# A change to a kernel

A Trainium2 kernel in Tile. Each change is traced through the code before it is run; then its result is given, and at the end why.

## The inputs

From the reference program:

~~~python
D_MODEL = 2048
BATCH = 1
SEQ = 256
DEPTH = 1
CHUNK = 64
D_MIX = D_MODEL
A_WIDTH = D_MIX // 4
A_HEAD_DIM = 128
A_HEADS = A_WIDTH // A_HEAD_DIM
A_BLOCK = 128
B_WIDTH = D_MIX // 4
POOL_WINDOWS = (2, 4, 8, 16)
POOL_GROUPS = len(POOL_WINDOWS)
B_GROUP = B_WIDTH // POOL_GROUPS
C_WIDTH = D_MIX - A_WIDTH - B_WIDTH
C_HEAD_DIM = 128
C_HEADS = C_WIDTH // C_HEAD_DIM
Q_BLOCK = 128
N_IN = 2 * A_WIDTH + B_WIDTH + 3 * C_WIDTH + C_HEADS
SPLITS = (A_WIDTH, 2 * A_WIDTH, 2 * A_WIDTH + B_WIDTH,
          2 * A_WIDTH + B_WIDTH + C_WIDTH, 2 * A_WIDTH + B_WIDTH + 2 * C_WIDTH,
          2 * A_WIDTH + B_WIDTH + 3 * C_WIDTH)
N_EXPERTS = 16
N_GROUPS = 4
EXPERTS_PER_GROUP = N_EXPERTS // N_GROUPS
TOPK_GROUP = 1
TOP_K = 2
D_EXPERT = D_MODEL // 2
MOE_BLOCK = 128
EPS = 1e-6
kernel_name = 'hybrid_gmlp_pool_fox_moe_encoder'
_drawn_inputs = setup_inputs
def setup_inputs(seed: int = 0) -> dict:
    key = jax.random.key(seed)
    ks = jax.random.split(key, 24)
    f32 = jnp.float32
    L, D = DEPTH, D_MODEL
    def nrm(k, shape, scale):
        return jax.random.normal(k, shape, f32) * scale
    return {
        'x': nrm(ks[0], (BATCH, SEQ, D), 1.0),
        'c': nrm(ks[1], (BATCH, D), 1.0),
        'w_ada': nrm(ks[2], (L, D, 6 * D), 0.5 * D ** -0.5),
        'b_ada': nrm(ks[3], (L, 6 * D), 0.02),
        'g_mix': 1.0 + nrm(ks[4], (L, D), 0.02),
        'g_ffn': 1.0 + nrm(ks[5], (L, D), 0.02),
        'w_in': nrm(ks[6], (L, D, N_IN), D ** -0.5),
        'a_ws': nrm(ks[7], (L, A_HEADS, A_BLOCK, A_BLOCK), 0.5 * A_BLOCK ** -0.5),
        'a_bs': 1.0 + nrm(ks[8], (L, A_HEADS, A_BLOCK), 0.02),
        'a_vg': 1.0 + nrm(ks[9], (L, A_HEADS, A_HEAD_DIM), 0.02),
        'b_w': nrm(ks[10], (L, POOL_GROUPS, B_GROUP, B_GROUP), B_GROUP ** -0.5),
        'b_scale': 1.0 + nrm(ks[11], (L, B_WIDTH), 0.02),
        'c_qg': 1.0 + nrm(ks[12], (L, C_HEAD_DIM), 0.02),
        'c_kg': 1.0 + nrm(ks[13], (L, C_HEAD_DIM), 0.02),
        'c_bf': jnp.linspace(0.0, 5.0, C_HEADS, dtype=f32)[None, :] + nrm(ks[14], (L, C_HEADS), 0.1),
        'w_out': nrm(ks[15], (L, D_MIX, D), D_MIX ** -0.5),
        'w_router': nrm(ks[16], (D, N_EXPERTS), D ** -0.5),
        'b_router': nrm(ks[17], (N_EXPERTS,), 0.01),
        'e_gate': nrm(ks[18], (L, N_EXPERTS, D, D_EXPERT), D ** -0.5),
        'e_up': nrm(ks[19], (L, N_EXPERTS, D, D_EXPERT), D ** -0.5),
        'e_down': nrm(ks[20], (L, N_EXPERTS, D_EXPERT, D), D_EXPERT ** -0.5),
    }
def setup_inputs(seed=0):
    import zlib
    import numpy as np
    out = dict(_drawn_inputs(seed))
    spreads = {}
    factors = {'g_mix': 7.895,
     'a_bs': 22.892,
     'a_vg': 48.471,
     'b_scale': 16.396,
     'c_qg': 64.0,
     'c_kg': 16.547,
     'g_ffn': 8.0,
     'b_router': 8.0}
    for name, (base, spread) in spreads.items():
        noise = np.random.default_rng([zlib.crc32(name.encode()), seed]).standard_normal(out[name].shape)
        drawn = base * np.exp(spread * noise) if base else spread * noise
        out[name] = __import__('jax').numpy.asarray(drawn.astype(out[name].dtype))
    for name, factor in factors.items():
        out[name] = (out[name] * factor).astype(out[name].dtype)
    return out
~~~

## The kernel

This version passes the check below. Parts that the changes do not touch are left out, as marked.

~~~python
from collections import deque
from contextlib import ExitStack
import numpy as np
import concourse.bass as bass
import concourse.bacc as bacc
import concourse.tile as tile
from concourse import mybir
from concourse.bass import ds
from concourse.bass_utils import run_bass_kernel_spmd
F32 = mybir.dt.float32
F32R = mybir.dt.float32r
I32 = mybir.dt.int32
PSUM = bass.MemoryType.PSUM
AF = mybir.ActivationFunctionType
OP = mybir.AluOpType
AX = mybir.AxisListType
SP = mybir.EngineType.SP
DVE = mybir.EngineType.DVE
T, D, FE, NE = 256, 2048, 1024, 16
KD = D // 128
N_IN = 4616
EPS = 1e-6
BIG = 4096.0
NEG = -1e30
ZU, ZV, ZP, ZQ, ZK, ZA, NZ = 0, 512, 1024, 1536, 2560, 3584, 4608
PRM = {}
_o = 0
for _n, _w in (("c", 16), ("bcol", 64), ("gmix", 16), ("gffn", 16), ("wfz", 128), ("bs", 4), ("bscale", 4), ("qg", 1),
               ("kg", 1), ("bf", 8), ("br", 16),
               ("wr", 256), ("vg", 512), ("wsT", 512), ("bw", 512)):
    PRM[_n] = (_o, _w)
    _o += _w
NPRM = _o
PRM_SMALL = PRM["wr"][0]
CAPS = [128] * 3 + [64] * 6 + [32] * 6 + [0]
ORDER = [9, 0, 3, 10, 1, 4, 11, 2, 5, 12, 6, 7, 13, 8, 14]
RING = 6
LOOK = 2
LOOK_ALL = 2
RING_MORE = 3
RING_LAST = 3
CHUNKS = [(0, 2), (2, 2), (4, 4), (8, 4), (12, 4)]
PLAN = [["n", "n", "n", "n0", "1h"], ["nn", "nn", "nn", "nn0", "1h"]] + \
    [["n", "n", "nm", "nn", "n", "n", "n0", "m", "1h"]] * 2
LAST = ["mwm", "mwm", "mwm", "mwam", "amwam", "mmwamm", "ammamm", "ammamgmx", "ammvamm", "ammsammpammtmm"]
G2 = [0, 1, 1, 1]
G2_LAST = (0, 0)
NG2 = 4
GAB = 2
RINGW = 2048
WSPLIT, WSO = "GGGGG", "G"
G1_AHEAD = 0
NORM = "GG"
M1A, M1B, M2A, M2B, G1 = "PPVV", "PPPP", "PPPP", "PPPP", "PVVV"
def body(tc, x_d, prm_d, bg_d, wada_d, win_d, wout_d, eg_d, eu_d, ed_d, out_d):
    nc = tc.nc
    root = ExitStack()
    root.enter_context(tc.manual_schedule())
    def pool(name, bufs=1, side=None, space=None):
        s = ExitStack()
        kw = {} if space is None else {"space": space}
        p = s.enter_context(tc.tile_pool(name=name, bufs=bufs, side=side, **kw))
        return p, s
    cst, s_cst = pool("cst")
    ringp, s_ring = pool("ring")
    small, s_small = pool("small", 2)
    ring_tiles = deque(ringp.tile([128, RINGW], F32, name=f"ring{i}") for i in range(RING))
    def ring():
        ring_tiles.rotate(-1)
        return ring_tiles[-1]
    todo = deque()
    def run_first():
        f, x, _ = todo.popleft()
        f(x) if x is not None else f()
    def step(prep, run, split=False):
        todo.append((run, prep(), split))
        while sum(p for _, _, p in todo) > LOOK or sum(x is not None for _, x, _ in todo) > LOOK_ALL:
            run_first()
    def then(f):
        todo.append((f, None, False)) if todo else f()
    def flush():
        while todo:
            run_first()
    V, S, G, E = nc.vector, nc.scalar, nc.gpsimd, nc.tensor
    def mm(out, lhsT, rhs, start=True, stop=True):
        E.matmul(out, lhsT=lhsT, rhs=rhs, start=start, stop=stop, skip_group_check=True)
    def split(hi, lo, src, eng=None):
        S.copy(hi, src)
        (eng or V).tensor_tensor(lo, src, hi.bitcast(F32), op=OP.subtract)
    def mm3(P, xh, xl, wh, wl, start, stop):
        mm(P, xh, wh, start, False)
        mm(P, xl, wh, False, False)
        mm(P, xh, wl, False, stop)
    c1, s_c1 = pool("c1", 1, side="right")
    prm1 = cst.tile([128, PRM_SMALL], F32, name="prm1")
    nc.scalar.dma_start(prm1, prm_d[:, :PRM_SMALL])
    prm2 = c1.tile([128, NPRM - PRM_SMALL], F32, name="prm2")
    def par(n):
        o, w = PRM[n]
        return prm1[:, o:o + w] if o < PRM_SMALL else prm2[:, o - PRM_SMALL:o - PRM_SMALL + w]
    xa = cst.tile([128, 2, D], F32, name="xa")
    for h in range(2):
        nc.sync.dma_start(xa[:, h, :], x_d[128 * h:128 * h + 128, :])
    jp = c1.tile([128, 256], F32, name="jp")
    G.iota(jp, pattern=[[1, 256]], base=0, channel_multiplier=-1, allow_small_or_imprecise_dtypes=True)
    ident = cst.tile([128, 128], F32, name="ident")
    V.tensor_scalar(ident, jp[:, :128], 0.0, None, op0=OP.is_equal)
    tri = c1.tile([128, 256], F32, name="tri")
    V.tensor_scalar(tri, jp, 0.0, None, op0=OP.is_ge)
    stri = c1.tile([128, 128], F32, name="stri")
    V.tensor_scalar(stri, jp[:, :128], 0.0, None, op0=OP.is_gt)
    ones = c1.tile([128, 128], F32, name="ones")
    V.memset(ones, 1.0)
    sel = cst.tile([128, 128], F32, name="sel")
    V.memset(sel, 0.0)
    for j in range(4):
        V.memset(sel[32 * j:32 * j + 1, :], 1.0)
    sel8 = c1.tile([128, 8], F32, name="sel8")
    V.tensor_copy(sel8, ident[:, 0:8])
    for j in range(1, 4):
        V.tensor_tensor(sel8, sel8, ident[:, 32 * j:32 * j + 8], op=OP.add)
    maskb = c1.tile([128, 256], F32, name="maskb")
    V.memset(maskb[:, :128], 0.0)
    V.tensor_scalar(maskb[:, 128:], jp[:, :128], 0.0, NEG, op0=OP.is_gt, op1=OP.mult)
    psA, s_psA = pool("psA", 1, space=PSUM)
    psM, s_psM = pool("psM", 3, space=PSUM)
    psT, s_psT = pool("psT", 1, space=PSUM)
    accs = [psA.tile([128, 512], F32, name=f"ada{i}") for i in range(2)]
    for a in accs:
        V.memset(a, 0.0)
    lgp = psA.tile([128, 512], F32, name="lgp")
# ... lines 132 to 134 left out
    def pm():
        return psM.tile([128, 512], F32, name="pm")
    tbanks = deque(psT.tile([128, 512], F32, name=f"pt{i}") for i in range(2))
    def pt():
        tbanks.rotate(-1)
        return tbanks[-1]
    bgt = cst.tile([8, 512], F32, name="bgt")
    nc.scalar.dma_start(bgt, bg_d.rearrange("a (q n) -> (a q) n", n=512))
    cact = cst.tile([128, KD], F32, name="cact")
    S.activation(cact, par("c"), AF.Silu)
    def ada_load(sec, k0, nk, g):
        n = 128 * nk
        r = RINGW // n
        w = ring().rearrange("p (k n) -> p k n", n=n)
        nc.sync.dma_start(w, wada_d[128 * r * g:128 * r * (g + 1), sec * D + 128 * k0:sec * D + 128 * k0 + n]
                          .rearrange("(k p) n -> p k n", p=128))
        return w
    def ada_parts(sec, k0, nk, after, acc, bias=None):
        P = accs[acc]
        r = 16 // nk
        ng = KD // r
        def one(g):
            def prep():
                return ada_load(sec, k0, nk, g)
            def run(w):
                for j in range(r):
                    k, t = r * g + j, j % 4
                    mm(P[32 * t:32 * t + 1, :128 * nk], cact[:, k:k + 1], w[:, j, :], start=k < 4,
                       stop=k >= KD - 4 and (t > 0 or bias is None))
                if g == ng - 1 and bias is not None:
                    mm(P[0:1, :], ident[0:8, bias:bias + 1], bgt, start=False)
                if g == ng - 1:
                    after(P)
            return prep, run
        return [one(g) for g in range(ng)]
    def sum_parts(sec, k0, nk, after, eng, tile_of, bias=None):
# ... lines 171 to 173 left out
        def one(g):
            def prep():
                w = ada_load(sec, k0, nk, g)
                if g == 0:
                    buf.append(tile_of()[:, :128 * nk])
                return w
            def run(w):
# ... lines 181 to 188 left out
                if g == ng - 1:
                    if bias is not None:
                        eng.scalar_tensor_tensor(a[0:8, :], bgt, ident[0:8, bias:bias + 1], a[0:8, :],
                                                 op0=OP.mult, op1=OP.add)
                    after(a)
            return prep, run
        return [one(g) for g in range(ng)]
    def steps(parts):
        return [lambda p=p: step(*p) for p in parts]
    def rows(P, nk):
        r4 = wk.tile([128, 512], F32, name="r4")[:, :128 * nk]
        S.copy(r4, P[:, :128 * nk])
        return r4
    def cols(r4, s, nk):
        p = pt()
        for m in range(nk):
            mm(p[:, m:m + 1], r4[:, 128 * m:128 * m + 128], s[:, 0:1])
        return p
    mod = cst.tile([128, 4, KD], F32, name="mod")
    bcol = par("bcol").rearrange("p (a k) -> p a k", a=4)
    def shift(i, k0, nk, p):
        s = slice(k0, k0 + nk)
        V.tensor_tensor(mod[:, i, s], p[:, 0:nk], bcol[:, i, s], op=OP.add)
    def scale(i, k0, nk, p, gain):
        s = slice(k0, k0 + nk)
        V.tensor_tensor(mod[:, i, s], p[:, 0:nk], bcol[:, i, s], op=OP.add)
        V.scalar_tensor_tensor(mod[:, i, s], mod[:, i, s], 1.0, par(gain)[:, s], op0=OP.add, op1=OP.mult)
    def rsqrt(out, ss, n, shape, name):
        v = small.tile(shape, F32, name=name + "v")
        t = small.tile(shape, F32, name=name + "t")
        V.tensor_scalar(v, ss, 1.0 / n, EPS, op0=OP.mult, op1=OP.add)
        S.activation(out, v, AF.Ln)
        S.activation(out, out, AF.Exp, scale=-0.5)
        V.tensor_tensor(t, out, out, op=OP.mult)
        V.tensor_tensor(t, t, v, op=OP.mult)
        V.tensor_scalar(t, t, -0.5, 1.5, op0=OP.mult, op1=OP.add)
        V.tensor_tensor(out, out, t, op=OP.mult)
    pb, s_pb = pool("pb", 1, side="right")
    hTs = [pb.tile([128, 2, 4, T], F32R, name=f"hT{i}") for i in range(2)]
    ylo = pb.tile([128, KD, T], F32R, name="ylo")
    def yhi(k):
        return hTs[0][:, (k - 8) // 4, k % 4, :] if k >= 8 else hTs[1][:, k // 4, k % 4, :]
    hp, s_hp = pool("hp", LOOK + 1, side="right")
    pa, s_pa = pool("pa")
    z = pa.tile([128, 2, NZ], F32, name="z")
    band0 = pa.tile([128, 4, 256], F32, name="band0")
    band1 = pa.tile([128, 4, 128], F32, name="band1")
    wk, s_wk = pool("wk", 2)
    ssx = cst.tile([128, 2], F32, name="ssx")
    for h in range(2):
        S.activation(hTs[h].rearrange("p a k t -> p (a k t)"), xa[:, h, :], AF.Square, accum_out=ssx[:, h:h + 1])
    rsx = cst.tile([128, 2], F32, name="rsx")
    rsqrt(rsx, ssx, D, [128, 2], "rx")
    diag = pa.tile([128, 2, 128], F32, name="diag")
    for h in range(2):
        V.tensor_scalar(diag[:, h, :], ident, rsx[:, h:h + 1], None, op0=OP.mult)
    def band(g):
        w = (2, 4, 8, 16)[g]
        rc = wk.tile([128, T], F32, name="hf")
        G.iota(rc, pattern=[[1, 256]], base=1, channel_multiplier=0, allow_small_or_imprecise_dtypes=True)
        V.tensor_scalar(rc, rc, float(w), None, op0=OP.min)
        V.reciprocal(rc, rc)
        V.scalar_tensor_tensor(rc, jp, float(w), rc, op0=OP.is_lt, op1=OP.mult)
        G.tensor_tensor(band0[:, g, :], rc, tri, op=OP.mult)
        G.tensor_tensor(band0[:, g, :128], band0[:, g, :128], ident, op=OP.subtract)
        rc = wk.tile([128, T], F32, name="hf")
        V.tensor_scalar(rc[:, :128], jp[:, :128], float(w), 1.0 / w, op0=OP.is_lt, op1=OP.mult)
        G.tensor_tensor(band1[:, g, :], rc[:, :128], tri[:, :128], op=OP.mult)
        G.tensor_tensor(band1[:, g, :], band1[:, g, :], ident, op=OP.subtract)
    wfz = par("wfz").rearrange("p (k e) -> p k e", e=8)
    def hbuf(q):
        return hTs[(len(CHUNKS) - q) % 2]
    def make_h(q):
# ... lines 262 to 264 left out
        for c in range(nk):
            k = k0 + c
            p = pt()
            for h in range(2):
                mm(p[:, 128 * h:128 * h + 128], xa[:, h, 128 * k:128 * k + 128], diag[:, h, :])
            t = wk.tile([128, T], F32, name="hf")
            V.tensor_scalar(t, p[:, :T], mod[:, 1, k:k + 1], mod[:, 0, k:k + 1], op0=OP.mult, op1=OP.add)
            split(hq[:, 0, c, :], hq[:, 1, c, :], t)
            if late is not None:
                late()
            def late(k=k, t=t):
                o = 32 * (k % 4)
                mm(fzp[o:o + 8, :], wfz[:, k, :], t, start=k < 4, stop=k >= KD - 4)
        todo.insert(1, (late, None, False)) if todo else late()
    PIECES = ["q1", "k1", "va1", "q2", "k2", "va2", "v", "u", "p"]
    PCOL = {"va2": ZA + 512, "q1": ZQ, "k1": ZK, "va1": ZA, "q2": ZQ + 512, "k2": ZK + 512,
            "v": ZV, "u": ZU, "p": ZP}
    SMALL = [(ZQ, 1024), (ZK, 1024), (ZA, 1024), (ZU, 1024), (ZP, 512)]
    def halves(src, engs, xs, banks, first, last, after):
        buf = []
        def one(a):
            def prep():
                if a == 0:
                    w = ring().rearrange("p (k n) -> p k n", k=4)
                    nc.sync.dma_start(w, src.rearrange("(k p) n -> p k n", p=128))
                    buf.append(w)
                hl = hp.tile([128, 2, 2, 512], F32R, name="whl")
                split(hl[:, 0], hl[:, 1], buf[0][:, 2 * a:2 * a + 2, :], engs[a])
                return hl
            def run(hl):
                P = banks()
                for h in range(2):
                    for c in range(2):
                        xh, xl = xs(2 * a + c, h)
                        mm3(P[h], xh, xl, hl[:, 0, c, :], hl[:, 1, c, :], first and a + c == 0, last and a + c == 2)
                if a == 1:
                    after(P)
# ... lines 302 to 304 left out
    def put(q, c0, P):
        for h in range(2):
            dst = z[:, h, c0:c0 + 512]
            if q == 0:
                S.copy(dst, P[h])
            else:
                V.tensor_tensor(dst, dst, P[h], op=OP.add)
    def hpart(q, c, h):
        hq, s = hbuf(q), slice(128 * h, 128 * h + 128)
        return hq[:, 0, c, s], hq[:, 1, c, s]
    WS = [{"V": V, "G": G}[c] for c in WSPLIT]
    def piece(q, name):
        c0 = PCOL[name]
        k0 = 128 * CHUNKS[q][0]
        P = []
        def banks():
            if not P:
                P.extend([pm(), pm()])
            return P
        halves(win_d[k0:k0 + 512, c0:c0 + 512], (V, WS[q]), lambda c, h: hpart(q, c, h), banks, True, True,
               lambda P: put(q, c0, P))
    def small_piece(q, c0, n):
        k0 = 128 * CHUNKS[q][0]
        buf = []
        def one(a):
            def prep():
                if a == 0:
                    w = ring()[:, :2 * n].rearrange("p (k n) -> p k n", k=2)
                    nc.sync.dma_start(w, win_d[k0:k0 + 256, c0:c0 + n].rearrange("(k p) n -> p k n", p=128))
                    buf.append(w)
                hl = hp.tile([128, 2, 2, 512], F32R, name="whl")
                split(hl[:, 0], hl[:, 1], buf[0][:, :, 512 * a:512 * a + 512], (V, WS[q])[a])
                return hl
            def run(hl):
                P = [pm(), pm()]
                for h in range(2):
                    for c in range(2):
                        mm3(P[h], *hpart(q, c, h), hl[:, 0, c, :], hl[:, 1, c, :], c == 0, c == 1)
                put(q, c0 + 512 * a, P)
            step(prep, run, True)
        for a in range(n // 512):
            one(a)
    hold = {}
    def col_mod(sec, i, chunk, gain=None, eng=None):
        k0, nk = chunk
        def fin(r, s):
            p = cols(r, s, nk)
            shift(i, k0, nk, p) if gain is None else scale(i, k0, nk, p, gain)
        def after(P):
            r4 = rows(P, nk)
            hold[i] = lambda: fin(r4, sel)
        def after_sum(a):
            hold[i] = lambda: fin(a, ones)
        if eng is None:
            return steps(ada_parts(sec, k0, nk, after, 0 if sec < 2 else 1))
        return steps(sum_parts(sec, k0, nk, after_sum, eng, lambda: wk.tile([128, 512], F32, name="ga", bufs=GAB)))
    for f in col_mod(0, 0, CHUNKS[0]) + col_mod(1, 1, CHUNKS[0], "gmix"):
        f()
    flush()
    hold[0]()
    hold[1]()
    make_h(0)
    nlf = pa.tile([128, 2, 8], F32, name="nlf")
    Fq = pa.tile([128, 2, 8], F32, name="Fq")
    fst = {}
    def forget_a():
        fs = wk.tile([128, 256], F32, name="hf")
        V.tensor_copy(fs, fzp)
        zf = pt()
        for h in range(2):
            mm(zf[:, 8 * h:8 * h + 8], fs[:, 128 * h:128 * h + 128], sel8)
        a = wk.tile([128, 2, 8], F32, name="fa")
        b = wk.tile([128, 2, 8], F32, name="fb")
# ... lines 378 to 381 left out
        S.activation(b, b, AF.Exp)
        S.activation(b, b, AF.Ln, bias=1.0)
        V.tensor_scalar(a, a, -1.0, 0.0, op0=OP.mult, op1=OP.max)
        V.tensor_tensor(nlf, a, b, op=OP.add)
    def forget_b():
        p = pt()
        mm(p[:, 0:8], tri[:, :128], nlf[:, 0, :])
        mm(p[:, 8:16], tri[:, :128], nlf[:, 1, :], stop=False)
        mm(p[:, 8:16], ones, nlf[:, 0, :], start=False)
        V.tensor_scalar(Fq, p[:, :16].rearrange("p (h e) -> p h e", h=2), -1.0, None, op0=OP.mult)
    sqj = wk.tile([128, 128], F32, name="sqj", bufs=1)
    sst = {}
    def squares(key, i, n, c0):
        if key not in sst:
            sst[key] = wk.tile([128, n, 2, 4], F32, name="ss" + key, bufs=1)
        for h in range(2):
            for e in range(4):
                S.activation(sqj, z[:, h, c0 + 128 * e:c0 + 128 * e + 128], AF.Square,
                             accum_out=sst[key][:, i, h, e:e + 1])
    def roots(key):
        ss = sst[key]
        r = wk.tile(list(ss.shape), F32, name="hr" + key, bufs=1)
        rsqrt(r, ss, 128, list(ss.shape), "hr" + key)
        sst[key] = r
    def norm(key, i, c0, engs):
        for h in range(2):
            v = z[:, h, c0:c0 + 512].rearrange("p (e d) -> p e d", e=4)
            engs[h].tensor_tensor(v, v, sst[key][:, i, h, :, None].to_broadcast([128, 4, 128]), op=OP.mult)
    NE_QK = tuple({"V": V, "G": G}[c] for c in NORM)
    qgs = pa.tile([128, 1], F32, name="qgs")
    V.tensor_scalar(qgs, par("qg"), 128.0 ** -0.5, None, op0=OP.mult)
    QK, SS, PT = {}, {}, {}
    def att_a(hd):
        p = pt()
        for i, c0 in enumerate((ZQ, ZK)):
            for h in range(2):
                E.transpose(p[:, 256 * i + 128 * h:256 * i + 128 * h + 128],
                            z[:, h, c0 + 128 * hd:c0 + 128 * hd + 128], ident)
        qk = wk.tile([128, 512], F32, name="qk")
        S.activation(qk[:, :256], p[:, :256], AF.Identity, scale=qgs)
        V.tensor_scalar(qk[:, 256:], p[:, 256:], par("kg"), None, op0=OP.mult)
        QK[hd] = qk
    def att_b(hd):
        qk = QK.pop(hd)
        p = pt()
        lb = [nlf[:, h, hd:hd + 1].to_broadcast([128, 128]) for h in range(2)]
        mm(p[:, 0:128], qk[:, 0:128], qk[:, 256:384], stop=False)
        mm(p[:, 0:128], lb[0], tri[:, :128], start=False)
        mm(p[:, 128:384], qk[:, 128:256], qk[:, 256:512], stop=False)
        mm(p[:, 128:384], lb[0], tri, start=False, stop=False)
        mm(p[:, 256:384], lb[1], tri[:, :128], start=False)
        s = wk.tile([128, 384], F32, name="s")
        V.scalar_tensor_tensor(s[:, :128], p[:, :128], Fq[:, 0, hd:hd + 1], maskb[:, 128:], op0=OP.add, op1=OP.add)
        V.scalar_tensor_tensor(s[:, 128:], p[:, 128:384], Fq[:, 1, hd:hd + 1], maskb, op0=OP.add, op1=OP.add)
        nm = wk.tile([128, 4], F32, name="nm")
        V.tensor_reduce(nm[:, 0:1], s[:, :128], AX.X, OP.max, negate=True)
        V.tensor_reduce(nm[:, 1:2], s[:, 128:], AX.X, OP.max, negate=True)
        S.activation(s[:, :128], s[:, :128], AF.Exp, bias=nm[:, 0:1], accum_out=nm[:, 2:3])
        S.activation(s[:, 128:], s[:, 128:], AF.Exp, bias=nm[:, 1:2], accum_out=nm[:, 3:4])
# ... lines 441 to 444 left out
    def att_c(hd):
        s = SS.pop(hd)
        p = pt()
        for i in range(3):
            E.transpose(p[:, 128 * i:128 * i + 128], s[:, 128 * i:128 * i + 128], ident)
        t = wk.tile([128, 384], F32, name="ptr")
        S.copy(t, p[:, :384])
        PT[hd] = t
    def att_d(hd):
        t = PT.pop(hd)
        c0 = ZA + 128 * hd
        p = pt()
        mm(p[:, :256], z[:, 0, c0:c0 + 128], t[:, :256], stop=False)
        mm(p[:, 128:256], z[:, 1, c0:c0 + 128], t[:, 256:], start=False)
        split(yhi(8 + hd), ylo[:, 8 + hd, :], p[:, :256])
    def att_step(i):
        for f, d in ((att_a, 0), (att_b, 1), (att_c, 2), (att_d, 3)):
            if 0 <= i - d < 8:
                f(i - d)
    wsT = par("wsT").rearrange("p (h t) -> p h t", h=4)
    def gm_gelu():
        G.memset(wsT[64:128, :, 0:64], 0.0)
        for c0 in (ZV, ZU):
            for h in range(2):
                S.activation(z[:, h, c0:c0 + 512], z[:, h, c0:c0 + 512], AF.Gelu_apprx_tanh)
    def gm_v():
        roots("v")
        norm("v", 0, ZV, (V, G))
        vg = par("vg").rearrange("p (e d) -> p e d", e=4)
        for h in range(2):
            v = z[:, h, ZV:ZV + 512].rearrange("p (e d) -> p e d", e=4)
            (V, G)[h].tensor_tensor(v, v, vg, op=OP.mult)
    def gm_sp():
        bs = par("bs")
        for e in range(4):
            p = pm()
            mm(p[:, :256], wsT[:, e, :], z[:, :, ZV + 128 * e:ZV + 128 * e + 128])
            u = z[:, :, ZU + 128 * e:ZU + 128 * e + 128]
            V.scalar_tensor_tensor(u, p[:, :256].rearrange("p (h d) -> p h d", h=2), bs[:, e:e + 1], u,
                                   op0=OP.add, op1=OP.mult)
    def gm_t():
        for e in range(4):
            p = pm()
            for h in range(2):
                E.transpose(p[:, 128 * h:128 * h + 128], z[:, h, ZU + 128 * e:ZU + 128 * e + 128], ident)
            split(yhi(e), ylo[:, e, :], p[:, :256])
    bw = par("bw").rearrange("p (g e) -> p g e", g=4)
    def pool_mix():
        bsc = par("bscale")
        ds_ = []
        for g in range(5):
            if g < 4:
                c0 = ZP + 128 * g
                p = pm()
                mm(p[:, :256], z[:, 0, c0:c0 + 128], band0[:, g, :], stop=False)
                mm(p[:, 128:256], z[:, 1, c0:c0 + 128], band1[:, g, :], start=False)
                d = wk.tile([128, 256], F32, name="hf")
                V.tensor_copy(d, p[:, :256])
# ... lines 503 to 510 left out
    def ENG(c):
        return {"P": None, "V": V, "G": G}[c]
# ... lines 513 to 520 left out
    def mods(n):
        for _ in range(min(n, len(mod2))):
            f, c = mod2.popleft()
            if c is not None:
                f0 = hold_next(c)
                f()
                then(f0)
            else:
                f()
    def hold_next(c):
        return lambda: hold[c]()
    last = len(CHUNKS) - 1
    for q in range(last):
# ... lines 534 to 536 left out
        for i in range(len(SMALL if half else PIECES)):
            if half:
                small_piece(q, *SMALL[i])
            else:
                piece(q, PIECES[i])
            if q == 0 and i < 4:
                then(lambda i=i: band(i))
            for c in PLAN[q][i]:
                if c == "m":
                    mods(1)
                elif c == "n":
                    nxt.popleft()()
                elif c == "h":
                    then(lambda q=q: make_h(q + 1))
                else:
                    then(lambda c=int(c): hold[c]())
        if q == 0:
            nc.scalar.dma_start(prm2, prm_d[:, PRM_SMALL:])
# ... lines 555 to 565 left out
    def att(n):
        for _ in range(min(n, len(steps_a))):
            then(lambda i=steps_a.popleft(): att_step(i))
    for i, order in enumerate(LAST):
        if i < len(PIECES):
            piece(last, PIECES[i])
        for c in order:
            if c == "a":
                att(1)
            elif c == "m":
                mods(1)
            elif c == "w":
                for f in work.get(PIECES[i], ()):
                    then(f)
            else:
                then(named[c])
    att(11)
    mods(len(mod2))
    flush()
    while tbanks[-1] is not accs[0]:
        tbanks.rotate(-1)
    tbanks.pop()
    V.memset(accs[0], 0.0)
    s_wk.close()
    s_pa.close()
    ring2, s_ring2 = pool("ring2")
    ring_tiles.extend(ring2.tile([128, RINGW], F32, name=f"ringm{i}") for i in range(RING_MORE))
    wk2, s_wk2 = pool("wk2", 2)
    ss1 = cst.tile([128, 2, 4], F32, name="ss1")
    def gate_args(sec, q, out):
        return sec, 4 * q, 4, lambda P: S.copy(out, P), q % 2, 4 * (sec // 3) + q
    wr = par("wr").rearrange("p (k e) -> p k e", e=16)
    wra = wk2.tile([128, KD, 16], F32, name="wra", bufs=1)
    V.tensor_tensor(wra, wr, mod[:, 3, :, None].to_broadcast([128, KD, 16]), op=OP.mult)
    lconst = wk2.tile([128, 16], F32, name="lconst", bufs=1)
    def logit_const():
        p = pt()
        for k in range(KD):
            mm(p[0:1, :16], mod[:, 2, k:k + 1], wr[:, k, :], start=k == 0, stop=k == KD - 1)
        S.copy(lconst[0:1, :], p[0:1, :16])
        p = pt()
        mm(p[:, :16], ones[0:1, :], lconst[0:1, :])
        S.copy(lconst, p[:, :16])
    mm(lgp.rearrange("p h e -> p (h e)"), maskb[:, :128], ident[:, :32], stop=False)
    rt, s_rt = pool("rt")
    def rtile(shape, name):
        return rt.tile(shape, F32, name=name)
    io512 = rtile([128, 512], "io512")
    G.iota(io512, pattern=[[1, 512]], base=0, channel_multiplier=0, allow_small_or_imprecise_dtypes=True)
    iow = {}
    for w in (128, 64, 32):
        iow[w] = cst.tile([128, 128], F32, name=f"iow{w}")
        G.iota(iow[w], pattern=[[0, 128 // w], [1, w]], base=0, channel_multiplier=0,
               allow_small_or_imprecise_dtypes=True)
    ioR = rtile([128, 16, 16], "ioR")
    G.iota(ioR, pattern=[[1, 16], [0, 16]], base=0, channel_multiplier=0, allow_small_or_imprecise_dtypes=True)
    ioE = rtile([128, 16, 16], "ioE")
    G.iota(ioE, pattern=[[0, 16], [1, 16]], base=0, channel_multiplier=0, allow_small_or_imprecise_dtypes=True)
    rev = rtile([128, 16], "rev")
    G.iota(rev, pattern=[[-1, 16]], base=16, channel_multiplier=0, allow_small_or_imprecise_dtypes=True)
    triE = rtile([128, 16, 16], "triE")
    V.tensor_tensor(triE, ioE, ioR, op=OP.is_lt)
    capR = rtile([128, 16], "capR")
    o = 0
    for w in (128, 64, 32, 0):
        n = CAPS.count(w)
        V.memset(capR[:, o:o + n], float(w))
        o += n
    limR = rtile([128, 16], "limR")
    V.tensor_scalar(limR, capR, -1.0, 512.0, op0=OP.mult, op1=OP.add)
    WO = (V, {"V": V, "G": G}[WSO])
    def wout_steps(n, Ps):
        def banks():
            if not Ps:
                Ps.extend([pm(), pm()])
            return Ps
        def one(g):
            def xs(c, h):
                k, s = 4 * g + c, slice(128 * h, 128 * h + 128)
                return yhi(k)[:, s], ylo[:, k, s]
            return lambda: halves(wout_d[512 * g:512 * g + 512, 512 * n:512 * n + 512], WO, xs, banks,
                                  g == 0, g == 3, lambda P: None)
        return [one(g) for g in range(4)]
    def x1_block(n, Ps, g1):
        for h in range(2):
            t = wk2.tile([128, 512], F32, name="xg")
            V.tensor_tensor(t, Ps[h], g1, op=OP.mult)
            xs = xa[:, h, 512 * n:512 * n + 512]
            (V if h else G).tensor_tensor(xs, xs, t, op=OP.add)
            S.activation(t, xs, AF.Square, accum_out=ss1[:, h, n:n + 1])
    x1T = {}
    def logit_a(n):
        x1T[n] = []
        for a in range(2):
            p = pt()
            for c in range(2):
                for h in range(2):
                    k = 4 * n + 2 * a + c
                    E.transpose(p[:, 256 * c + 128 * h:256 * c + 128 * h + 128], xa[:, h, 128 * k:128 * k + 128], ident)
            t = wk2.tile([128, 512], F32, name="x1T", bufs=2)
            if a:
                S.copy(t, p)
            else:
                V.tensor_copy(t, p)
            x1T[n].append(t)
    def logit_b(n):
        for a in range(2):
            for c in range(2):
                for h in range(2):
                    k = 4 * n + 2 * a + c
                    mm(lgp[:, h, :], x1T[n][a][:, 256 * c + 128 * h:256 * c + 128 * h + 128], wra[:, k, :],
                       start=False, stop=k == KD - 1)
    def g1_bc(n):
        p = pt()
        mm(p, sel if n == 0 or G1[n] == "P" else ones, r4s[n])
        g1 = wk2.tile([128, 512], F32, name="g1")
        S.copy(g1, p)
        return g1
    def grow():
        return wk2.tile([128, 512], F32, name="grow", bufs=2)
    def grow2():
        return wk2.tile([128, 512], F32, name="grow2", bufs=4)
    def g1_steps(n):
        r4s.append(grow())
        if n == 0:
            S.copy(r4s[0], g1_first[0])
            return []
        if G1[n] == "P":
            return steps(ada_parts(*gate_args(2, n, r4s[n])))
        return steps(sum_parts(2, 4 * n, 4, lambda a: None, ENG(G1[n]), lambda: r4s[n], n))
    r4s = []
    g1q = deque()
    def g1_load(n):
        for _ in range(n):
            while not g1q and len(r4s) < 4:
                g1q.extend(g1_steps(len(r4s)))
            if g1q:
                g1q.popleft()()
    g1_load(G1_AHEAD)
    r2, g2p, g1s = [], deque(), {}
    def g2_run(n):
        for _ in range(min(n, len(g2p))):
            step(*g2p.popleft())
    for n in range(4):
        Ps = []
        ws = wout_steps(n, Ps)
        for g in range(4):
            ws[g]()
            g1_load(1)
            if n == 3 and g == 0:
                r2 += [grow2() for _ in range(4)]
                for q in range(4):
                    g2p.extend(ada_parts(*gate_args(5, q, r2[q])))
            if n == 3:
                for _ in range(G2[g]):
                    step(*g2p.popleft())
            if n == 0 and g == 3:
                then(logit_const)
            if g == 1 and n > 0:
                then(lambda n=n: logit_a(n - 1))
            if g == 2:
                then(lambda n=n: g1s.__setitem__(n, g1_bc(n)))
                if n > 0:
                    then(lambda n=n: logit_b(n - 1))
        then(lambda n=n, Ps=Ps: x1_block(n, Ps, g1s[n]))
    g2_run(G2_LAST[0])
    flush()
    logit_a(3)
    g2_run(G2_LAST[1])
    flush()
    logit_b(3)
    ssum = cst.tile([128, 2], F32, name="ssum")
    V.tensor_reduce(ssum, ss1, AX.X, OP.add)
    rs1 = cst.tile([128, 2], F32, name="rs1")
    rsqrt(rs1, ssum, D, [128, 2], "r1")
    B3 = [128, 2, 16]
    sc = rtile(B3, "sc")
    for h in range(2):
        V.scalar_tensor_tensor(sc[:, h, :], lgp[:, h, :], rs1[:, h:h + 1], lconst, op0=OP.mult, op1=OP.add)
    S.activation(sc, sc, AF.Exp, scale=-1.0)
    V.tensor_scalar(sc, sc, 1.0, None, op0=OP.add)
    V.reciprocal(sc, sc)
    sl = rtile(B3, "sl")
    V.tensor_tensor(sl, sc, par("br")[:, None, :].to_broadcast(B3), op=OP.add)
    s4 = sl.rearrange("p h (g e) -> p (h g) e", g=4)
    p6 = rtile([128, 8, 6], "p6")
    V.tensor_tensor(p6[:, :, 0:3], s4[:, :, 0:3], s4[:, :, 1:4], op=OP.add)
    V.tensor_tensor(p6[:, :, 3:5], s4[:, :, 0:2], s4[:, :, 2:4], op=OP.add)
    V.tensor_tensor(p6[:, :, 5:6], s4[:, :, 0:1], s4[:, :, 3:4], op=OP.add)
    gs = rtile([128, 2, 4], "gs")
    V.tensor_reduce(gs.rearrange("p h g -> p (h g)"), p6, AX.X, OP.max)
    m1 = rtile([128, 2], "m1")
    def first_max(val, n, name):
        oh = rtile([128, 2, n], name)
        V.tensor_reduce(m1, val, AX.X, OP.max)
        V.tensor_tensor(oh, val, m1[:, :, None].to_broadcast([128, 2, n]), op=OP.is_ge)
        V.tensor_tensor(oh, oh, rev[:, None, :n].to_broadcast([128, 2, n]), op=OP.mult)
        V.tensor_reduce(m1, oh, AX.X, OP.max)
        V.tensor_tensor(oh, oh, m1[:, :, None].to_broadcast([128, 2, n]), op=OP.is_equal)
        return oh
    gm = first_max(gs, 4, "gm")
    gmx = gm.rearrange("p h g -> p (h g)")[:, :, None].to_broadcast([128, 8, 4])
    V.tensor_tensor(s4, s4, gmx, op=OP.mult)
    V.tensor_scalar(gm, gm, -1.0, -NEG, op0=OP.add, op1=OP.mult)
    V.tensor_tensor(s4, s4, gmx, op=OP.add)
    oh1 = first_max(sl, 16, "oh1")
    V.scalar_tensor_tensor(sl, oh1, 2 * NEG, sl, op0=OP.mult, op1=OP.add)
    oh2 = first_max(sl, 16, "oh2")
    M = rtile(B3, "M")
    V.tensor_tensor(M, oh1, oh2, op=OP.add)
    g2_run(len(g2p) - NG2)
    pp = pt()
    mm(pp[:, 0:16], stri, M[:, 0, :])
    mm(pp[:, 16:32], stri, M[:, 1, :], stop=False)
    mm(pp[:, 16:32], ones, M[:, 0, :], start=False)
    mm(pp[:, 32:48], ones, M[:, 0, :], stop=False)
    mm(pp[:, 32:48], ones, M[:, 1, :], start=False)
    g2_run(16)
    flush()
    pos = rtile([128, 3, 16], "pos")
    V.tensor_copy(pos, pp[:, :48].rearrange("p (a e) -> p a e", a=3))
    cnt = pos[:, 2, :]
    SQ = [128, 16, 16]
    tmp = rtile(SQ, "tmp")
    def rowb(v):
        return v[:, None, :].to_broadcast(SQ)
    def colb(v):
        return v[:, :, None].to_broadcast(SQ)
    def pick(out, mat, row):
        V.tensor_tensor(tmp, mat, rowb(row), op=OP.mult)
        V.tensor_reduce(out, tmp, AX.X, OP.add)
    key = rtile([128, 16], "key")
    V.scalar_tensor_tensor(key, cnt, 16.0, rev, op0=OP.mult, op1=OP.add)
    rank = rtile([128, 16], "rank")
    V.tensor_tensor(tmp, rowb(key), colb(key), op=OP.is_gt)
    V.tensor_reduce(rank, tmp, AX.X, OP.add)
    ohR = rtile(SQ, "ohR")
    V.tensor_tensor(ohR, ioR, rowb(rank), op=OP.is_equal)
    order = rtile([128, 16], "order")
    pick(order, ohR, ioE[:, 0, :])
    irow = cst.tile([1, 128], I32, name="irow")
    V.tensor_copy(irow[:, 0:16], order[0:1, :])
    start = rtile([128, 16], "start")
    V.tensor_tensor(tmp, rowb(key), colb(key), op=OP.is_lt)
    pick(start, tmp, cnt)
    s_hp.close()
    s_pb.close()
    s_c1.close()
    pg2, s_pg2 = pool("pg2", 1, side="right")
    g2w = {w: pg2.tile([128, 2048 * w // 128], F32, name=f"g2w{w}") for w in (128, 64, 32)}
    ring_tiles.extend(pg2.tile([128, RINGW], F32, name=f"ringl{i}") for i in range(RING_LAST))
    XT = pg2.tile([128, KD, 512], F32, name="XT")
    oneh = pg2.tile([128, 2, 512], F32, name="oneh")
    sl1 = rtile(B3, "sl1")
    sl2 = rtile([128, 2, 2], "sl2")
    V.tensor_tensor(sl1, pos[:, 0:2, :], start[:, None, :].to_broadcast(B3), op=OP.add)
    t3 = rtile(B3, "t3")
    for i, oh in enumerate((oh1, oh2)):
        V.tensor_tensor(t3, sl1, oh, op=OP.mult)
        V.tensor_reduce(sl2[:, i, :], t3, AX.X, OP.add)
    oht = rtile([128, 512], "oht")
    for h in range(2):
        V.tensor_scalar(oneh[:, h, :], io512, sl2[:, 0, h:h + 1], rs1[:, h:h + 1], op0=OP.is_equal, op1=OP.mult)
        V.tensor_scalar(oht, io512, sl2[:, 1, h:h + 1], rs1[:, h:h + 1], op0=OP.is_equal, op1=OP.mult)
        V.tensor_tensor(oneh[:, h, :], oneh[:, h, :], oht, op=OP.add)
    def gather(half, k, bank):
        o = slice(256 * half, 256 * half + 256)
        p = bank()
        for h in range(2):
            mm(p[:, :256], xa[:, h, 128 * k:128 * k + 128], oneh[:, h, o], start=h == 0, stop=h == 1)
        if k % 2 or half == 0:
            S.activation(XT[:, k, o], p[:, :256], AF.Identity, scale=mod[:, 3, k:k + 1], bias=mod[:, 2, k:k + 1])
        else:
            V.tensor_scalar(XT[:, k, o], p[:, :256], mod[:, 3, k:k + 1], mod[:, 2, k:k + 1], op0=OP.mult, op1=OP.add)
    staR = rtile([128, 16], "staR")
    stc = rtile([128, 16], "stc")
    pick(staR, ohR, start)
    V.tensor_tensor(stc, staR, limR, op=OP.min)
    V.tensor_copy(irow[:, 32:48], stc[0:1, :])
    for k in range(KD):
        gather(0, k, pm)
    cntR = rtile([128, 16], "cntR")
    pick(cntR, ohR, cnt)
    gate = rtile(B3, "gate")
    V.tensor_tensor(gate, sc, M, op=OP.mult)
    den = rtile([128, 2], "den")
    V.tensor_reduce(den, gate, AX.X, OP.add)
    V.reciprocal(den, den)
    V.tensor_tensor(gate, gate, den[:, :, None].to_broadcast(B3), op=OP.mult)
    posR = cst.tile([128, 2, 16], F32, name="posR")
    gatR = cst.tile([128, 2, 16], F32, name="gatR")
    posO = cst.tile([128, 2, 16], F32, name="posO")
    gatO = cst.tile([128, 2, 16], F32, name="gatO")
    dlt = rtile([128, 16], "dlt")
    V.tensor_tensor(dlt, staR, stc, op=OP.subtract)
    V.tensor_scalar(t3, M, -BIG, BIG, op0=OP.mult, op1=OP.add)
    V.tensor_tensor(t3, t3, pos[:, 0:2, :], op=OP.add)
    for h in range(2):
        pick(posR[:, h, :], ohR, t3[:, h, :])
        pick(gatR[:, h, :], ohR, gate[:, h, :])
    ovf = rtile([128, 16], "ovf")
    V.tensor_tensor(ovf, cntR, capR, op=OP.is_gt)
    ovi = rtile([128, 16], "ovi")
    pick(ovi, triE, ovf)
    nov = rtile([128, 1], "nov")
    V.tensor_reduce(nov, ovf, AX.X, OP.add)
    V.tensor_copy(irow[:, 48:49], nov[0:1, :])
    ohO = rtile(SQ, "ohO")
    V.tensor_tensor(ohO, ioR, rowb(ovi), op=OP.is_equal)
    V.tensor_tensor(ohO, ohO, rowb(ovf), op=OP.mult)
    ov = rtile([128, 16], "ov")
    pick(ov, ohO, order)
    V.tensor_copy(irow[:, 64:80], ov[0:1, :])
    st2 = rtile([128, 16], "st2")
    st2c = rtile([128, 16], "st2c")
    V.tensor_tensor(st2, staR, capR, op=OP.add)
    V.tensor_scalar(st2c, st2, 384.0, None, op0=OP.min)
    pick(ov, ohO, st2c)
    V.tensor_copy(irow[:, 80:96], ov[0:1, :])
    V.tensor_tensor(st2, st2, st2c, op=OP.subtract)
    V.tensor_tensor(st2, st2, capR, op=OP.subtract)
    for h in range(2):
        V.tensor_tensor(ov, posR[:, h, :], capR, op=OP.is_lt)
        V.scalar_tensor_tensor(ov, ov, BIG, posR[:, h, :], op0=OP.mult, op1=OP.add)
        V.tensor_tensor(ov, ov, st2, op=OP.add)
        pick(posO[:, h, :], ohO, ov)
        pick(gatO[:, h, :], ohO, gatR[:, h, :])
        V.tensor_tensor(posR[:, h, :], posR[:, h, :], dlt, op=OP.add)
    for w in (128, 64, 32):
# ... lines 895 to 908 left out
    def bank():
        return psB.tile([128, 512], F32, name="bank")
    def lbank():
        return psL.tile([128, 512], F32, name="lbank")
    fill = deque()
    mo, s_mo = pool("mo", 2)
    def onehot_T(w, pos_of, gate_of):
        g = mo.tile([128, 2, 128], F32, name="oh")
        p = bank()
        for h in range(2):
            V.tensor_scalar(g[:, h, :], iow[w], pos_of(h), gate_of(h), op0=OP.is_equal, op1=OP.mult)
            E.transpose(p[:, 128 * h:128 * h + 128], g[:, h, :], ident)
        gt = mo.tile([128, 256], F32, name="gt")
        S.copy(gt, p[:, :256])
        return gt
    def up_stage(w, xr, load):
        nt = 128 // w
        fb = FE // nt
        P = [lbank() for _ in range(max(2, 2 * fb // 512))]
# ... lines 928 to 951 left out
        hid = mo.tile([128, FE], F32, name="hid", bufs=1)
# ... lines 953 to 961 left out
    def hid_T(w, hid):
        nc_ = 8 * w // 128
        hT2 = mo.tile([128, 8, 128], F32, name="hidT", bufs=1)
        for b in range((nc_ + 3) // 4):
            p = bank()
            n = min(4, nc_)
            for c in range(n):
                E.transpose(p[:, 128 * c:128 * c + 128], hid[:, 512 * b + 128 * c:512 * b + 128 * c + 128], ident)
            V.tensor_copy(hT2[:, 4 * b:4 * b + n, :], p[:, :128 * n].rearrange("p (c s) -> p c s", c=n))
        def lhs(kk):
            js, c = divmod(kk, nc_)
            return hT2[:, c, w * js:w * js + w]
        return lhs
    def down_stage(w, hid, load):
# ... lines 976 to 979 left out
        P = [lbank() for _ in range(nb)]
# ... lines 981 to 988 left out
        y = mo.tile([128, D], F32, name="y", bufs=1)
# ... lines 990 to 992 left out
    def scatter(w, y, gt, done=None):
# ... lines 994 to 996 left out
        def one(h, b, j):
            p = bank()
            mm(p, gt[w * j:w * j + w, 128 * h:128 * h + 128], y[w * j:w * j + w, 512 * b:512 * b + 512])
            c0 = db * j + 512 * b
            a = xa[:, h, c0:c0 + 512]
            V.tensor_tensor(a, a, p, op=OP.add)
            if done is not None:
                done(h, c0)
        return [lambda h=h, b=b, j=j: one(h, b, j) for h in range(2) for b in range(nb) for j in range(nt)]
    def store(h, c0):
        nc.scalar.dma_start(out_d[128 * h:128 * h + 128, c0:c0 + 512], xa[:, h, c0:c0 + 512])
    def down_last(w, hid, gt, load):
# ... lines 1009 to 1011 left out
        for b in range(4):
            P = lbank()
# ... lines 1014 to 1021 left out
            y = mo.tile([128, 512], F32, name="yl")
            V.tensor_tensor(y, P, g2w[128][:, c0:c0 + 512], op=OP.mult)
            if late is not None:
                late()
            def late(y=y, c0=c0):
                for h in range(2):
                    p = bank()
                    mm(p, gt[:, 128 * h:128 * h + 128], y)
                    a = xa[:, h, c0:c0 + 512]
                    V.tensor_tensor(a, a, p, op=OP.add)
                    store(h, c0)
        late()
    def make_load(e):
        def load(v, src, r0, nr, c0=0, ncol=None):
            ncol = src.shape[2] if ncol is None else ncol
            nc.sync.dma_start(v, src[ds(e, 1), r0:r0 + nr, c0:c0 + ncol].rearrange("a (k p) n -> p (a k) n", p=128))
        return load
    def reg(i, engines, hi, why):
        return nc.values_load(irow[0:1, i:i + 1], engines=engines, min_val=0, max_val=hi,
                              skip_runtime_bounds_check_because=why)
    why = "computed on the chip within these bounds"
    pend = None
    def tokens(r):
        w = CAPS[r]
        s0 = reg(32 + r, [DVE], 512 - w, why)
        xr = mo.tile([128, KD, 128], F32, name="xr", bufs=1)
        for a in range(4):
            V.tensor_copy(xr[:, 4 * a:4 * a + 4, :w], XT[:, 4 * a:4 * a + 4, ds(s0, w)])
        return xr
    xr = tokens(ORDER[0])
    for i, r in enumerate(ORDER):
        w = CAPS[r]
        load = make_load(reg(r, [SP], NE - 1, why))
        gts = []
        if pend is not None:
            fill.extend(scatter(*pend))
        elif i == 0:
            fill.extend(lambda k=k: (gather(1, k, bank), gather(1, k + 1, bank)) for k in range(0, KD, 2))
        fill.insert(1, lambda: gts.append(onehot_T(w, lambda h: posR[:, h, r:r + 1], lambda h: gatR[:, h, r:r + 1])))
# ... lines 1061 to 1070 left out
    with tc.For_i(0, n_ov, 1) as i, ExitStack() as inner:
        mo = inner.enter_context(tc.tile_pool(name="mo2", bufs=1))
        psL = inner.enter_context(tc.tile_pool(name="psL2", bufs=6, space=PSUM))
        psB = inner.enter_context(tc.tile_pool(name="psB2", bufs=2, space=PSUM))
# ... lines 1075 to 1078 left out
        pg = mo.tile([128, 4], F32, name="pg")
# ... lines 1080 to 1083 left out
        xr = mo.tile([128, KD, 128], F32, name="xr")
# ... lines 1085 to 1093 left out
def kernel(**inputs):
    a = {n: np.asarray(v) for n, v in inputs.items()}
    def col(v, n):
        return v.reshape(n, 128).T
    def bc(v):
        return np.broadcast_to(v.reshape(1, -1), (128, v.size))
# ... lines 1100 to 1122 left out
    args = [nc.dram_tensor(n, v.shape, mybir.dt.from_np(v.dtype), kind="ExternalInput").ap()
            for n, v in arrays.items()]
    args.append(nc.dram_tensor("out_0_dram", (T, D), F32, kind="ExternalOutput").ap())
# ... lines 1126 to 1130 left out
~~~

## The check

Each version is built for the chip and then run in the instruction-level simulator with its race detector on. The run must end, and the outputs must be finite and agree with the reference within bounds. A version can fail by a data race, a semaphore race, a deadlock, NaN or inf, wrong values, a read of memory that it has not written, or a refusal by the build. The simulator fills memory that was never written with NaN and refuses most reads of bytes that still belong to an earlier tile. Tile gives a tile its slot at its first write; tiles of one tag take their slots in the order in which the code first writes them, while other ready work may be reordered; a deadlock over slots is found when the kernel is built.

## Change 1, to the kernel above

~~~diff
--- before.py
+++ after.py
@@ -44,7 +44,6 @@
     [["n", "n", "nm", "nn", "n", "n", "n0", "m", "1h"]] * 2
 LAST = ["mwm", "mwm", "mwm", "mwam", "amwam", "mmwamm", "ammamm", "ammamgmx", "ammvamm", "ammsammpammtmm"]
 G2 = [0, 1, 1, 1]
-G2_LAST = (0, 0)
 NG2 = 4
 GAB = 2
 RINGW = 2048
@@ -592,6 +591,7 @@
     ring_tiles.extend(ring2.tile([128, RINGW], F32, name=f"ringm{i}") for i in range(RING_MORE))
     wk2, s_wk2 = pool("wk2", 2)
     ss1 = cst.tile([128, 2, 4], F32, name="ss1")
+    lnj = cst.tile([128, 1], F32, name="lnj")
     def gate_args(sec, q, out):
         return sec, 4 * q, 4, lambda P: S.copy(out, P), q % 2, 4 * (sec // 3) + q
     wr = par("wr").rearrange("p (k e) -> p k e", e=16)
@@ -623,6 +623,10 @@
     G.iota(ioE, pattern=[[0, 16], [1, 16]], base=0, channel_multiplier=0, allow_small_or_imprecise_dtypes=True)
     rev = rtile([128, 16], "rev")
     G.iota(rev, pattern=[[-1, 16]], base=16, channel_multiplier=0, allow_small_or_imprecise_dtypes=True)
+    ec = rtile([16, 1], "ec")
+    G.iota(ec, pattern=[[1, 1]], base=0, channel_multiplier=1, allow_small_or_imprecise_dtypes=True)
+    revc = rtile([16, 1], "revc")
+    V.tensor_scalar(revc, ec, -1.0, 16.0, op0=OP.mult, op1=OP.add)
     triE = rtile([128, 16, 16], "triE")
     V.tensor_tensor(triE, ioE, ioR, op=OP.is_lt)
     capR = rtile([128, 16], "capR")
@@ -653,8 +657,11 @@
             xs = xa[:, h, 512 * n:512 * n + 512]
             (V if h else G).tensor_tensor(xs, xs, t, op=OP.add)
             S.activation(t, xs, AF.Square, accum_out=ss1[:, h, n:n + 1])
+    def root_x1():
+        V.tensor_reduce(ssum, ss1, AX.X, OP.add)
+        rsqrt(rs1, ssum, D, [128, 2], "r1")
     x1T = {}
-    def logit_a(n):
+    def logit_a(n, between=None):
         x1T[n] = []
         for a in range(2):
             p = pt()
@@ -663,7 +670,10 @@
                     k = 4 * n + 2 * a + c
                     E.transpose(p[:, 256 * c + 128 * h:256 * c + 128 * h + 128], xa[:, h, 128 * k:128 * k + 128], ident)
             t = wk2.tile([128, 512], F32, name="x1T", bufs=2)
-            if a:
+            if a and between is not None:
+                between()
+                V.tensor_copy(t, p)
+            elif a:
                 S.copy(t, p)
             else:
                 V.tensor_copy(t, p)
@@ -721,6 +731,8 @@
                     step(*g2p.popleft())
             if n == 0 and g == 3:
                 then(logit_const)
+            if n == 3 and g == 2:
+                then(lambda: S.activation(lnj, ones[:, 0:1], AF.Ln))
             if g == 1 and n > 0:
                 then(lambda n=n: logit_a(n - 1))
             if g == 2:
@@ -728,16 +740,11 @@
                 if n > 0:
                     then(lambda n=n: logit_b(n - 1))
         then(lambda n=n, Ps=Ps: x1_block(n, Ps, g1s[n]))
-    g2_run(G2_LAST[0])
     flush()
-    logit_a(3)
-    g2_run(G2_LAST[1])
-    flush()
+    ssum = cst.tile([128, 2], F32, name="ssum")
+    rs1 = cst.tile([128, 2], F32, name="rs1")
+    logit_a(3, root_x1)
     logit_b(3)
-    ssum = cst.tile([128, 2], F32, name="ssum")
-    V.tensor_reduce(ssum, ss1, AX.X, OP.add)
-    rs1 = cst.tile([128, 2], F32, name="rs1")
-    rsqrt(rs1, ssum, D, [128, 2], "r1")
     B3 = [128, 2, 16]
     sc = rtile(B3, "sc")
     for h in range(2):
@@ -775,16 +782,13 @@
     V.tensor_tensor(M, oh1, oh2, op=OP.add)
     g2_run(len(g2p) - NG2)
     pp = pt()
+    for h in range(2):
+        mm(pp[:, 32:48], ones, M[:, h, :], h == 0, h == 1)
+    for h in range(2):
+        mm(pp[0:16, 48:49], M[:, h, :], ones[:, 0:1], h == 0, h == 1)
     mm(pp[:, 0:16], stri, M[:, 0, :])
     mm(pp[:, 16:32], stri, M[:, 1, :], stop=False)
     mm(pp[:, 16:32], ones, M[:, 0, :], start=False)
-    mm(pp[:, 32:48], ones, M[:, 0, :], stop=False)
-    mm(pp[:, 32:48], ones, M[:, 1, :], start=False)
-    g2_run(16)
-    flush()
-    pos = rtile([128, 3, 16], "pos")
-    V.tensor_copy(pos, pp[:, :48].rearrange("p (a e) -> p a e", a=3))
-    cnt = pos[:, 2, :]
     SQ = [128, 16, 16]
     tmp = rtile(SQ, "tmp")
     def rowb(v):
@@ -795,16 +799,30 @@
         V.tensor_tensor(tmp, mat, rowb(row), op=OP.mult)
         V.tensor_reduce(out, tmp, AX.X, OP.add)
     key = rtile([128, 16], "key")
-    V.scalar_tensor_tensor(key, cnt, 16.0, rev, op0=OP.mult, op1=OP.add)
+    keyc = rtile([16, 1], "keyc")
+    V.scalar_tensor_tensor(key, pp[:, 32:48], 16.0, rev, op0=OP.mult, op1=OP.add)
+    V.scalar_tensor_tensor(keyc, pp[0:16, 48:49], 16.0, revc, op0=OP.mult, op1=OP.add)
+    rkc = rtile([16, 17], "rkc")
+    V.tensor_scalar(rkc[:, 0:16], key[0:16, :], keyc, None, op0=OP.is_gt)
+    V.tensor_reduce(rkc[:, 16:17], rkc[:, 0:16], AX.X, OP.add)
+    ohc = rtile([16, 16], "ohc")
+    V.tensor_scalar(ohc, ioE[0:16, 0, :], rkc[:, 16:17], None, op0=OP.is_equal)
+    po = pt()
+    mm(po[:, 0:16], ec.to_broadcast([16, 128]), ohc)
+    g2_run(16)
+    flush()
+    irow = cst.tile([1, 128], I32, name="irow")
+    V.tensor_copy(irow[:, 0:16], po[0:1, 0:16])
+    order = rtile([128, 16], "order")
+    V.tensor_copy(order, po[:, 0:16])
+    pos = rtile([128, 3, 16], "pos")
+    V.tensor_copy(pos, pp[:, :48].rearrange("p (a e) -> p a e", a=3))
+    cnt = pos[:, 2, :]
     rank = rtile([128, 16], "rank")
     V.tensor_tensor(tmp, rowb(key), colb(key), op=OP.is_gt)
     V.tensor_reduce(rank, tmp, AX.X, OP.add)
     ohR = rtile(SQ, "ohR")
     V.tensor_tensor(ohR, ioR, rowb(rank), op=OP.is_equal)
-    order = rtile([128, 16], "order")
-    pick(order, ohR, ioE[:, 0, :])
-    irow = cst.tile([1, 128], I32, name="irow")
-    V.tensor_copy(irow[:, 0:16], order[0:1, :])
     start = rtile([128, 16], "start")
     V.tensor_tensor(tmp, rowb(key), colb(key), op=OP.is_lt)
     pick(start, tmp, cnt)
~~~

### Trace

1. The hunks in order.
- `G2_LAST` is removed.
- New SBUF tile `lnj` [128,1] in `cst`.
- New `rt` tiles `ec` and `revc`, [16,1]: a GpSimd iota and a VectorE `tensor_scalar`.
- `root_x1` wraps the reduce of `ss1` into `ssum` and the `rsqrt` into `rs1`.
- `logit_a` gains `between`. At a=1 it runs, and the copy from the `pt()` bank to `x1T` moves to VectorE.
- A ScalarE `Ln` of `ones[:, 0:1]` into `lnj` at n=3, g=2.
- Two `g2_run` calls and one `flush` go. `ssum` and `rs1` are declared before `logit_a(3, root_x1)`.
- The matmul groups into bank `pp` are reordered, with a new group `pp[0:16, 48:49]`.
- `key` reads PSUM. New tiles `keyc`, `rkc`, `ohc` and bank `po`. `g2_run(16)`, `flush()` and `pos` move below, and `order` and `irow` come from `po`.

2. Removed calls. `g2_run(0)` loops over `range(min(0, len(g2p)))` and issues nothing. The second `flush()` found `todo` empty after the first, since `logit_a` queues nothing. No instruction or wait goes with them, and `G2_LAST` has no other use in the printed code.

3. `ec` and `revc`. `pattern=[[1, 1]], base=0, channel_multiplier=1` gives ec[p] = p for p = 0..15. Then revc[p] = 16 − p. `rev` has `pattern=[[-1, 16]], base=16`, so rev[j] = 16 − j, and the two agree at p = j. Both are SBUF tiles starting at partition 0, which GpSimd may write.

4. `lnj`. It reads `ones`, written by `V.memset(ones, 1.0)` in pool `c1`. `s_c1.close()` comes later, after `start`. Ln(1) is finite, and nothing reads `lnj`. Its ScalarE neighbours are copies and the `Square` with `accum_out`. The Trainium skill, ScalarE: Activation LUTs, says the compiler back end places a table load before each activation that needs one, so the later `Ln` and `Exp` get their set.

5. `root_x1`. Is `ss1` complete when it is reduced? `x1_block(3, ...)` is queued by `then` and runs in the `flush()` that precedes `logit_a(3, root_x1)`. Columns n = 0..3 for h = 0, 1 are all written by then. `ssum` and `rs1` are bound before the call, so the closure resolves. In `logit_a(3)`, a=0 fills one `pt()` bank and copies it. Then a=1 fills another bank, runs `between()` and copies. `rsqrt` touches only SBUF (`r1v`, `r1t` in `small`) and calls no `pt()`, so bank p is intact at the copy. The `x1T` tag still holds two tiles against `bufs=2`, and `logit_b(2)` released the earlier pair.

6. Flags in bank `pp`. The Trainium skill, PSUM — Partial Sum Buffer, states that a first matmul clears the written-bits of the whole bank on the quadrants it writes, leaves the data alone, and that matmuls complete in program order.
- `pp[:, 32:48]`, h=0, start: clears four quadrants and writes. At h=1 it adds. The count row is complete.
- `pp[0:16, 48:49]`, h=0, start: K=128, M=16, N=1. It clears quadrant 0 and writes column 48. At h=1 it adds.
- `pp[:, 0:16]`, start and stop: clears the bits and writes.
- `pp[:, 16:32]`: start, then `start=False` adds `ones` times `M[:, 0, :]`.

Does a start fall inside an open group? No: each group's two matmuls are adjacent, and later starts remove only bits. Columns 32:48 and column 48 keep their sums.

7. Reads of `pp`. `key` reads `pp[:, 32:48]`, all written. `keyc` reads `pp[0:16, 48:49]`, only the 16 written partitions. Each instruction has one PSUM tensor input, with `rev` or `revc` in SBUF. `pos` reads columns 0:48, written on all 128 partitions. Tile orders same-bank accesses of two engines on one tile.

8. Bank rotation. Is `po` the same bank as `pp`, or does something overwrite either before it is read? `tbanks` starts with two tiles. The loop `while tbanks[-1] is not accs[0]: tbanks.rotate(-1)` can only end if `accs[0]` was added, and `tbanks.pop()` then removes it. The adding line is left out, at lines 513 to 520 or 555 to 565. The printed code has two banks here already: `logit_a` and `logit_const` take the two in turn. With two, `pp` = X and `po` = Y. `po` overwrites the other `logit_a(3)` bank, whose copy to `x1T` is traced earlier.

Between the matmuls and the reads of `po` and `pp` come `g2_run(16)` and `flush()`. These run `ada_parts` steps from `gate_args(5, q, r2[q])`. They write `accs[q % 2]` and end with `S.copy(out, P)`. No `pt()` call appears in them, and `accs[0]` is out of the rotation. The next `pt()` user, if any, comes after `pos`. Both banks hold until they are read.

9. The g2 counts. nk=4 gives r=4 and ng=4, so 16 steps. `G2` consumes 0+1+1+1 = 3, leaving 13. `g2_run(len(g2p) - NG2)` takes 9, and `g2_run(16)` takes the last 4. The split is the same as before, and only VectorE work and one matmul slip in ahead of the last four.

10. The new order, with numbers. keyc[e] = 16·cnt[e] + 16 − e, equal to key[e]. All values are at most 16·256+16, which is exact in fp32. `rkc[e, j] = key[j] > keyc[e]` uses a [16,1] pointer scalar on partition 0. Summing over j gives the rank. The old `rank` is `rowb(key) > colb(key)` summed over the last axis, so rank[i] counts key[j] > key[i], the same direction.

Take counts 40, 70, 40 for e = 0, 1, 2. The keys are 656, 1135, 654 and the ranks are 1, 0, 2. `ioE[0:16, 0, :]` holds j, so ohc[e, j] = (j == rank[e]). Then po[m, j] = Σ e·ohc[e, j], giving order = 1, 0, 2. The old pick gave order[r] = Σ e·(r == rank[e]), also 1, 0, 2. The term 16 − e spans 1..16, so a tie needs 16·Δcnt = Δe with |Δe| ≤ 15, which forces Δcnt = 0 and Δe = 0. The keys are distinct and `ohc` is a permutation.

11. The `po` matmul operands. `ec.to_broadcast([16, 128])` is the stationary operand: K=16, M=128, free step 0. `ohc` is [16,16]. Both start at partition 0, and the output is fp32 PSUM. Dim 0 still steps one partition. `att_b` feeds the same form, `nlf[:, h, hd:hd + 1].to_broadcast([128, 128])`, as lhsT. The values are small integers, so the products are exact. `po[:, 0:16]` is written on 128 partitions, covering both reads. `irow[:, 0:16]` converts fp32 to int32 in SBUF, and the narrow-write rule does not arise. `reg` reads `irow` much later. `pick(ov, ohO, order)` reads `order` after its write, and `cnt` is read by `pick(start, ...)` after `pos`.

12. Space. The new tiles add a few hundred bytes per partition at most. The total cannot be formed from the printed lines. No PSUM bank is added.

13. Weighing. No fault is found on the printed lines. The riskiest new access is the deferred read of `pp` and `po` across `g2_run(16)` and `flush()`. It is closed by `tbanks.pop()` and by `ada_parts` writing only `accs[acc]`. The interleaved start flags close by the adjacency in step 6. The residual risk is a build refusal over SBUF padding of the seven new small tiles or over a 16-partition operand. The version is expected to pass.

Verdict before the run: it passes the check (chance of passing: 85 in 100).

### Result

The version passed the check.

## Why change 1 passed

A near version produced NaN or inf:

~~~text
NonfiniteError: dt.float32@ident_83_set:[[128, 128], [1, 1]]_acted has 127 nonfinite elements, 99.21875%
~~~

From that version to this one:

~~~diff
--- before.py
+++ after.py
@@ -733,5 +733,5 @@
                 then(logit_const)
             if n == 3 and g == 2:
-                then(lambda: S.activation(lnj, ident[:, 0:1], AF.Ln))
+                then(lambda: S.activation(lnj, ones[:, 0:1], AF.Ln))
             if g == 1 and n > 0:
                 then(lambda n=n: logit_a(n - 1))
~~~

The added activation writes `lnj`, which nothing reads, so its value looks irrelevant. The simulator still checks it. In the near version the input was `ident[:, 0:1]`. `ident` is `jp[:, :128]` compared equal to 0.0, and `jp` holds j − p, so column 0 is 1 on partition 0 and 0 on partitions 1 to 127. Ln of 0 is not finite. That gives 127 of 128 elements, 99.21875%, exactly the count in the message, whose operand is `ident_83_set` with 128 partitions and one column. The rule comes from the message: a nonfinite activation result stops the run even when no instruction consumes it. Whether that dead value would matter on a chip is not run.

This version reads `ones[:, 0:1]`, filled by `V.memset(ones, 1.0)` and alive until `s_c1.close()`, so Ln gives 0 on every partition. The Ln in `rsqrt` is protected by adding `EPS` to a sum of squares first.

The other fragile place is bank `pp`. The Trainium skill, PSUM — Partial Sum Buffer, states that a first matmul clears written-bits over the bank but keeps the data. Each group's matmuls are adjacent, so no start lands inside an open sum. The pass settles nothing about the chip.

The trace in hindsight. Step 4 decided it: it traced `ones` to its memset and found Ln of 1 finite. Step 6 closed the bank flags.

Step 12 holds at "a few hundred bytes per partition at most": six new tiles appear, and the SBUF `order` existed before. Their raw sizes are 4+4+4+4+68+64 = 148 bytes. Step 13's "seven new small tiles" is six: `lnj`, `ec`, `revc`, `keyc`, `rkc`, `ohc`. Step 10's "at most 16·256+16" holds, as do its keys 656, 1135, 654. Step 9 undercounts at "one matmul": three new matmuls come ahead of the last four steps, the two into `pp[0:16, 48:49]` and the one into `po`.

Step 8 rested on left-out lines for adding `accs[0]` to `tbanks`, and step 11 leaned on `att_b` for the broadcast stationary operand. The pass settles both for the build and simulator, along with SBUF space.

To carry over. When a change adds an activation whose output nothing reads, evaluate the function on every partition of its input: Ln of an identity column is nonfinite on 127 partitions, while Ln of a column of ones is 0.
